# Attention-retention layer with product-key expert lookup over nine token blocks

A Trainium2 kernel in raw Bass, and a series of changes to it. Each change is traced through the code, then its result is given.

The kernel carries nine token blocks (eight of 128 rows and a sample of 64) through norm, input projection, attention and retention, output projection, second norm, query projection and a product-key choice of experts. Expert rows are gathered by the gpsimd queue into a ring of 14 tiles; the vector queue dots the `u` rows with the token and the tensor queue sums the `v` rows in quads of four. `PLAN` lists this expert work as items in one order, and on the scalar, vector and tensor queues a `Threader` interleaves the items of a phase with the block steps at positions that `Pace.slot` computes. The sync queue streams the weights through three `wbuf` slots and loads the token rows and stores the `x1` rows, caches and states. Nothing but counted semaphores orders the queues against each other.

## The inputs

The reference program's inputs, by name, type and shape:

~~~text
x_prompt: float32 [1, 1024, 1024]
x_sample: float32 [1, 64, 1024]
cache_attn_k: float32 [1, 1, 128, 2, 64]
cache_attn_v: float32 [1, 1, 128, 2, 64]
state_ret: float32 [1, 1, 8, 64, 64]
attn_norm_g: float32 [1, 1024]
w_in: float32 [1, 1024, 2816]
attn_sinks: float32 [1, 8]
ret_norm_g: float32 [1, 512]
w_out: float32 [1, 1024, 1024]
ffn_norm_g: float32 [1, 1024]
peer_w_q: float32 [1, 1024, 2048]
peer_sub_keys: float32 [1, 8, 2, 128, 128]
peer_u: float32 [1, 16384, 1024]
peer_v: float32 [1, 16384, 1024]
final_norm_g: float32 [1024]
~~~

## The kernel

This version passes the check below. Parts that the changes do not touch are left out, as marked.

~~~python
from contextlib import ExitStack
import numpy as np
import concourse.bass as bass
from concourse import mybir
ALU = mybir.AluOpType
ACT = mybir.ActivationFunctionType
F32 = mybir.dt.float32
I32 = mybir.dt.int32
U32 = mybir.dt.uint32
AX_X = mybir.AxisListType.X
P = 128
D = 1024
KC = D // P
CHUNK = 64
WINDOW = 128
HD = 64
HEADS = 8
KVH = 2
RH = 8
AW = HEADS * HD
KVW = KVH * HD
RW = RH * HD
IN_W = AW + 2 * KVW + 4 * RW
C_KA, C_VA = AW, AW + KVW
C_QR = AW + 2 * KVW
C_KR, C_VR, C_GT = C_QR + RW, C_QR + 2 * RW, C_QR + 3 * RW
PH = 8
NKEY = 128
TOPK = 16
HC = 2 * PH
EPS = 1e-6
SLOTS = PH * TOPK
PROMPT_BLOCKS = 8
NBLK = PROMPT_BLOCKS + 1
SAMPLE = PROMPT_BLOCKS
MASKED_DIST = 1e30 * 256
WCOLS = 256
N_IN, N_OUT, N_Q = IN_W // WCOLS, D // WCOLS, 2 * PH * 128 // WCOLS
PIECES = N_IN + N_OUT + N_Q
WRING = 3
EARLY = 8
EARLY_LOADS = EARLY + 2
UXBUF = 2
UBUF = 4
VBUF = 5
WORK = 6144
RING = 14
SLOPES = [2.0 ** (-8.0 * (h + 1) / HEADS) for h in range(HEADS)]
def rows(b):
    return CHUNK if b == SAMPLE else P
def u_slots(b):
    return SLOTS // 2 if b == SAMPLE else SLOTS
def u_before(b):
    return SLOTS * b
def v_before(b):
    return P * b
def v_token(b, i):
    groups = rows(b) // 32
    return 32 * (i % groups) + i // groups
PHASES = [
    ([0], []),
    ([1, 2], [(0, None), (None, 0, 0, 64)]),
    ([3, 4], [(1, 0, 64, 128), (2, 1)]),
    ([5, 6], [(3, 2), (4, 3)]),
    ([7, 8], [(5, 4), (6, 5)]),
    ([], [(7, 6), (8, 7), (None, 8)]),
]
def place(b):
    return 2 if b == 0 else next(blocks.index(b) for blocks, _ in PHASES if b in blocks)
def sharing(b):
    return [c for c in range(b + 1) if place(c) == place(b)]
QUAD = 4
PIECE = 16
LEAD = 8
def v_quads(b):
    return rows(b) // QUAD
def quads_before(b):
    return P * b // QUAD
def pieces_before(b):
    return P * b // PIECE
def seg_items(prev, seg):
    (u, v), (first, end) = seg[:2], seg[2:] or (0, P)
    us = [("u", u, k) for k in range(u_slots(u))] if u is not None else []
    vs = [("v", v, k) for k in range(first, min(end, rows(v)))] if v is not None else []
    lead = LEAD if us else 0
    items = [("load", u, 0)] * bool(us) + us[:lead // 2]
    if vs and not first:
        items.append(("spread", v, 0))
    items += us[lead // 2:lead]
    if prev[1] is not None:
        items.append(("final", prev[1], 0))
    if not vs:
        return items + us[lead:] + [("weights", u, 0)]
    at, n = lead, len(vs) // QUAD
    for q in range(n):
        items += vs[QUAD * q:QUAD * q + QUAD]
        through = first // QUAD + q
        piece = through // (PIECE // QUAD) + 1
        if through % (PIECE // QUAD) == 1 and piece * PIECE < rows(v):
            items.append(("spread", v, piece))
        to = min(len(us), lead + -(-len(us) * (q + 1) // n))
        items += us[at:to]
        if us and at < len(us) == to:
            items.append(("weights", u, 0))
        at = max(at, to)
    return items
def plan():
    prev, out = (None, None), []
    for _, segs in PHASES:
        items = []
        for seg in segs:
            items += seg_items(prev, seg)
            u, v = seg[:2]
            prev = (u, v if v is not None and (seg[3:] or (rows(v),))[0] >= rows(v) else None)
        out.append(items)
    out[-1].append(("final", prev[1], 0))
    return out
PLAN = plan()
def gather_order():
    order = {}
    for items in PLAN:
        for kind, b, k in items:
            if kind == "u":
                order["u", u_before(b) + k] = len(order)
            elif kind == "v":
                order["v", v_before(b) + k] = len(order)
    return order
class Pace:
    NORM, PIECE, ATTN, PEER, BEGUN_PEER = 6, 3.6, 55, 105, 58
    SPARE = 6
    def __init__(self, blocks, items):
        g = len(blocks)
        begun = blocks == PHASES[1][0]
        self.slots = len(items)
        at, self.base = 0.0, {}
        for name, width in (("norm1", 0 if begun else g * self.NORM),
                            ("w_in", g * (N_IN - EARLY * begun) * self.PIECE), ("attn", g * self.ATTN),
                            ("w_out", g * N_OUT * self.PIECE), ("norm2", g * self.NORM),
                            ("w_q", g * N_Q * self.PIECE),
                            ("peer", g * (self.BEGUN_PEER if begun else self.PEER))):
            self.base[name] = at
            at += width
        self.total = at
        self.floors = []
        for n, (kind, u, _) in enumerate(items):
            if kind == "load" and u + UXBUF in blocks:
                self.floors.append((self.base["norm2"] + self.NORM * blocks.index(u + UXBUF), n + 1))
        self.done = {"w_in": g * EARLY} if begun else {}
        self.width = {"norm1": self.NORM, "norm2": self.NORM, "attn": self.ATTN,
                      "peer": self.BEGUN_PEER if begun else self.PEER,
                      "w_in": self.PIECE, "w_out": self.PIECE, "w_q": self.PIECE}
    def slot(self, step, n, part=0.0):
        at = self.base[step] + self.width[step] * (n - self.done.get(step, 0) + part)
        n = int(at / self.total * (self.slots - self.SPARE)) if self.slots else 0
        return max([n] + [end for start, end in self.floors if at >= start])
def shape_constants():
    q = np.arange(P)
    k = np.arange(-WINDOW, P)
    qc, kc = q // CHUNK, k // CHUNK
    valid = (kc[None, :] <= qc[:, None]) & (kc[None, :] >= qc[:, None] - WINDOW // CHUNK)
    dist = np.where(valid, np.abs(q[:, None] - k[None, :]), MASKED_DIST).astype(np.float32)
    lg = np.log(1.0 - 2.0 ** (-5.0 - np.arange(RH))).astype(np.float32).astype(np.float64)
    scale = HD ** -0.5
    j, i = np.arange(P)[:, None], np.arange(P)[None, :]
    seen = (j // CHUNK) <= (i // CHUNK)
    decay = np.zeros((P, 2, RH // 2, P))
# ... lines 167 to 178 left out
    iota = np.tile(np.arange(TOPK), (P, 1))
# ... lines 180 to 182 left out
CONST_WIDTHS = [WINDOW + P, RH * P, RH // 2 * P, 2 * RH, RH, TOPK, P]
def hymba_peer_program(nc, x_prompt, x_sample, cache_attn_k, cache_attn_v, state_ret, attn_norm_g, w_in,
# ... lines 185 to 189 left out
    def w_piece(n):
        if n < N_IN:
            view, n = w_views[0], n
        elif n < N_IN + N_OUT:
            view, n = w_views[1], n - N_IN
        else:
            view, n = w_views[2], n - N_IN - N_OUT
        return view[:, :, n * WCOLS:(n + 1) * WCOLS]
    def x_rows(b):
        return x_sample[0] if b == SAMPLE else x_prompt[0, b * P:(b + 1) * P, :]
    def y_rows(b):
        return y_sample[0] if b == SAMPLE else y_prompt[0, b * P:(b + 1) * P, :]
    x1_dram = nc.dram_tensor("x1_scratch", (NBLK, P, D), F32).ap()
    with ExitStack() as ctx:
        def sb(name, shape, dt=F32):
            return ctx.enter_context(nc.sbuf_tensor(name, shape, dt))
        def sem(name):
            return ctx.enter_context(nc.semaphore(name))
# ... lines 208 to 239 left out
        def part(n):
            off[0] += n
            assert off[0] <= WORK
            return work[:, off[0] - n:off[0]]
        KW = WINDOW + P
# ... lines 245 to 294 left out
        ps = ctx.enter_context(nc.psum_tensor("ps", [P, 8, 512], F32))
        B_UX, B_ACC = 4, 6
# ... lines 297 to 346 left out
            def __init__(self, item):
                self.item = item
            def phase(self, n):
                blocks, _ = PHASES[n]
                self.pace, self.todo, self.at = Pace(blocks, PLAN[n]), PLAN[n], 0
            def upto(self, n):
                while self.at < min(n, len(self.todo)):
                    self.item(*self.todo[self.at])
                    self.at += 1
            def step(self, name, n, part=0.0):
                self.upto(self.pace.slot(name, n, part))
            def rest(self):
                self.upto(len(self.todo))
        class Chain:
            def __init__(self, eng, own):
                self.eng, self.own, self.count, self.last = eng, own, {}, None
            def put(self, ins, signal=None):
                signal = signal or self.own
                ins.then_inc(signal, 1)
                self.count[signal.name] = self.count.get(signal.name, 0) + 1
                self.last = (signal, self.count[signal.name])
            def settle(self):
                self.eng.wait_ge(*self.last)
        following = PHASES[1][0]
        early_h = {3: 0, 6: 1}
        order = gather_order()
        gathers = {n: kind for kind, n in order.items()}
        def await_tile(eng, kind, n):
            at = order[kind, n]
            eng.wait_ge(landed[at % RING], 16 * (at // RING + 1))
            return ring[:, at % RING, :]
        def nothing(*_):
            pass
        @block.sync
        def _(sp):
            def load_piece(blocks, n):
                b0, G = blocks[0], len(blocks)
                m = n - WRING
                if m < 0 and b0:
                    sp.wait_ge(q_done, N_Q * b0)
                elif 0 <= m < N_IN:
                    sp.wait_ge(in_done, N_IN * b0 + (m + 1) * G)
                elif N_IN <= m < N_IN + N_OUT:
                    sp.wait_ge(out_done, N_OUT * b0 + (m - N_IN + 1) * G)
                elif m >= 0:
                    sp.wait_ge(q_done, N_Q * b0 + (m - N_IN - N_OUT + 1) * G)
                sp.dma_start(wbuf[:, n % WRING], w_piece(n)).then_inc(w_landed[n % WRING], 16)
            def stream(blocks, ns):
                b0, G = blocks[0], len(blocks)
                for n in ns:
                    m = n - WRING
                    if m < 0:
                        load_piece(blocks, n)
                        continue
                    name, first = (("w_in", 0) if m < N_IN else ("w_out", N_IN) if m < N_IN + N_OUT
                                   else ("w_q", N_IN + N_OUT))
                    if m == N_IN:
                        for g, b in enumerate(blocks):
                            if b >= SAMPLE - 1:
                                th.step("attn", g, 1.0)
                                store_window_and_state(b)
                    if m == N_IN + N_OUT:
                        for g, b in enumerate(blocks):
                            th.step("norm2", g)
                            T = rows(b)
                            sp.wait_ge(x1_ready, N_OUT * b0 + (N_OUT - 1) * G + g + 1)
                            sp.dma_start(x1_dram[b, 0:T, :], x_of[b][0:T, :]).then_inc(x1_stored[place(b)], 16)
                    th.step(name, (m - first) * G + G - 1, 0.5)
                    load_piece(blocks, n)
            def load_x(b):
                g, users = place(b), sharing(b)
                if len(users) > 1:
                    sp.wait_ge(h2_ready, users[-2] + 1)
                    sp.wait_ge(x1_stored[g], 16 * (len(users) - 1))
                sp.dma_start(x_of[b][0:rows(b), :], x_rows(b)).then_inc(x_landed[g], 16)
            def store_window_and_state(b):
                T = rows(b)
                sp.wait_ge(proj_ready, N_IN * NBLK)
                for c, old, dst_p, dst_s in ((C_KA, cache_k, new_k_prompt, new_k_sample),
                                             (C_VA, cache_v, new_v_prompt, new_v_sample)):
                    dst = (dst_s if b == SAMPLE else dst_p)[0, 0].rearrange("t h d -> t (h d)")
                    sp.dma_start(dst[WINDOW - T:WINDOW, :], proj_of[b][0:T, c:c + KVW]).then_inc(side_stored, 16)
                    if b == SAMPLE:
                        sp.wait_ge(cache_in, 64)
                        sp.dma_start(dst[0:WINDOW - T, :], old[T:WINDOW, :]).then_inc(side_stored, 16)
                sp.wait_ge(state_ready, b + 1)
                dst = (new_s_sample if b == SAMPLE else new_s_prompt)[0, 0].rearrange("(a e) d f -> e d a f", e=2)
                for e in range(2):
                    half = slice(HD * e, HD * e + HD)
                    src = state[half, :, half] if b == SAMPLE else state_p[half, :, :]
                    sp.dma_start(dst[e], src).then_inc(side_stored, 16)
            th = Threader(nothing)
            for n_phase, (blocks, _) in enumerate(PHASES):
                th.phase(n_phase)
                th.upto(1)
                G = len(blocks)
                if not G:
                    th.rest()
                    continue
                b0 = blocks[0]
                if b0 == 0:
                    load_x(0)
                    sp.dma_start(const[:], tables).then_inc(consts_in, 16)
                    for t, src in ((g_attn, attn_norm_g[0]), (g_ffn, ffn_norm_g[0]), (g_ret, ret_norm_g[0]),
                                   (sinks, attn_sinks[0]), (g_fin, final_norm_g)):
                        sp.dma_start(t[:], src.partition_broadcast(P)).then_inc(consts_in, 16)
                    sp.dma_start(sims[:, :, :], peer_sub_keys[0].rearrange("h c n d -> n (h c) d")
                                 ).then_inc(keys_in, 16)
                    sp.dma_start(cache_k[:], cache_attn_k[0, 0].rearrange("t h d -> t (h d)")).then_inc(cache_in, 16)
                    sp.dma_start(cache_v[:], cache_attn_v[0, 0].rearrange("t h d -> t (h d)")).then_inc(cache_in, 16)
                    old = state_ret[0, 0].rearrange("(a e) d f -> e d a f", e=2)
                    for e in range(2):
                        half = slice(HD * e, HD * e + HD)
                        sp.dma_start(state_s[half, :, :], old[e]).then_inc(cache_in, 16)
                if b0 == 0:
                    stream(blocks, range(N_IN))
                    for b in following:
                        load_x(b)
                    stream(blocks, range(N_IN, PIECES))
                    stream(following, range(EARLY_LOADS))
                elif blocks == PHASES[1][0]:
                    stream(blocks, range(EARLY_LOADS, PIECES))
                else:
                    stream(blocks, range(WRING))
                    for b in blocks:
                        load_x(b)
                    stream(blocks, range(WRING, PIECES))
                if blocks[-1] == SAMPLE:
                    th.step("peer", G - 1, 0.98)
                    sp.wait_ge(expert_ready, 2 * NBLK)
                    low, high = slice(0, 64), slice(64, 128)
                    for buf, i, cols in ((u_idx, SAMPLE % UBUF, high), (u_gate, SAMPLE % UBUF, high),
                                         (u_x, SAMPLE % UXBUF, slice(0, D))):
                        width = cols.stop - cols.start
                        sp.dma_start(buf[high, i, 0:width], buf[low, i, cols]).then_inc(sample_packed, 16)
                th.rest()
            sp.wait_ge(y_stored, 16 * NBLK)
            sp.wait_ge(side_stored, 16 * 10)
            for b in (0, PROMPT_BLOCKS - 1, SAMPLE):
                sp.wait_ge(x1_stored[place(b)], 16 * len(sharing(b)))
        @block.gpsimd
        def _(pool):
            pool.memset(spread[:], 0.0).then_inc(cleared, 1)
            pool.memset(weight[:], 0.0).then_inc(cleared, 1)
            pool.memset(state[:, :, :], 0.0).then_inc(cleared, 1)
            def gather(at, table, idx):
                if at >= RING:
                    kind, n = gathers[at - RING]
                    if kind == "u":
                        pool.wait_ge(dots_done, n + 1)
                    else:
                        pool.wait_ge(summed, n // QUAD + 1)
                pool.indirect_dma_start(ring[:, at % RING, :], None, table,
                                        bass.IndirectOffsetOnAxis(ap=idx, axis=0)).then_inc(landed[at % RING], 16)
            def item(kind, b, k):
                if kind == "u":
                    i, n = b % UBUF, u_before(b) + k
                    if b == 0 and k == 0:
                        pool.wait_ge(first_experts, 1)
                        pool.wait_ge(x1_stored[place(0)], 16)
                    if k == (SLOTS // 2 if b == 0 else 0):
                        pool.wait_ge(expert_ready, 2 * b + 1)
                        if b == SAMPLE:
                            pool.wait_ge(sample_packed, 48)
                    gather(order["u", n], u_table, u_idx[:, i, k:k + 1])
                elif kind == "v":
                    i, n, t = b % VBUF, v_before(b) + k, v_token(b, k)
                    if k == 0:
                        pool.wait_ge(expertT_ready, b + 1)
                    gather(order["v", n], v_table, v_idx[:, i, t:t + 1])
            th = Threader(item)
            for n_phase, (blocks, _) in enumerate(PHASES):
                th.phase(n_phase)
                th.rest()
        @block.scalar
        def _(act):
            ch = Chain(act, act_step)
            copy = nc.scalar.copy
            def item(kind, b, k):
                if kind == "v" and k == 0:
                    act.wait_ge(x1_stored[place(b)], 16 * len(sharing(b)))
                    if b:
                        act.wait_ge(y_stored, 16 * b)
                    act.dma_start(x1_v[0:rows(b), :], x1_dram[b, 0:rows(b), :]).then_inc(x1_in, 16)
                elif kind == "weights":
                    n = u_slots(b)
# ... lines 533 to 547 left out
                elif kind == "final":
                    final(b)
            def spread_out(v, piece):
                n, groups = pieces_before(v) + piece, rows(v) // 32
                runs = PIECE // groups
                act.wait_ge(weightT_ready, v + 1)
                if n >= 2:
                    act.wait_ge(summed, (n - 1) * PIECE // QUAD)
                else:
                    act.wait_ge(cleared, 3)
# ... lines 558 to 568 left out
            def final(v):
                T = rows(v)
                act.wait_ge(fin_ms, v + 1)
                ch.put(nc.scalar.activation(fin_s[0:T, 2:3], fin_s[0:T, 1:2], ACT.Sqrt), fin_sd)
                act.wait_ge(y_ready, v + 1)
                act.dma_start(y_rows(v), x1_v[0:T, :]).then_inc(y_stored, 16)
            def square_sum(b, g, ms, sd, sq):
                T = rows(b)
                if ch.last:
                    ch.settle()
                ch.put(nc.scalar.activation(junk[0:T, :], x_of[b][0:T, :], ACT.Square,
                                            accum_out=norm_s[0:T, g:g + 1]), sq)
                act.wait_ge(ms, b + 1)
                ch.put(nc.scalar.activation(norm_s[0:T, 4 + g:5 + g], norm_s[0:T, 2 + g:3 + g], ACT.Sqrt), sd)
            def four(bank, T):
                return ps[:, bank, :].rearrange("p (c t) -> p c t", c=4)[:, :, 0:T]
            def squares_1(blocks):
                for g, b in enumerate(blocks):
                    th.step("norm1", g)
                    act.wait_ge(x_landed[place(b)], 16 * len(sharing(b)))
                    if b == 0:
                        act.wait_ge(cleared, 3)
                    square_sum(b, g, ms1_ready, sd1_ready, sq1_ready)
            def h_copied(g, b):
                T = rows(b)
                th.step("norm1", g, 0.5)
                for i in range(2):
                    act.wait_ge(h_tr, 2 * b + i + 1)
                    ch.put(copy(act_of[b][:, 4 * i:4 * i + 4, 0:T], four(i, T)), hT_ready)
            def projected(blocks, pieces):
                G = len(blocks)
                for p in pieces:
                    for g, b in enumerate(blocks):
                        m = p * G + g
                        th.step("w_in", m, 0.5)
                        act.wait_ge(in_done, N_IN * blocks[0] + m + 1)
                        T = rows(b)
                        dst, src = proj_of[b][0:T, p * WCOLS:(p + 1) * WCOLS], ps[0:T, 2 + m % 2, 0:WCOLS]
                        if p < KVH:
                            dst = proj_of[b][0:T, 0:AW].rearrange("p (j v d) -> p j v d", v=KVH, d=HD)[:, :, p, :]
                            src = src.rearrange("p (j d) -> p j d", d=HD)
                        ch.put(copy(dst, src), proj_ready)
            th = Threader(item)
            for n_phase, (blocks, _) in enumerate(PHASES):
                th.phase(n_phase)
                G = len(blocks)
                if not G:
                    th.rest()
                    continue
                b0 = blocks[0]
                begun = blocks == following
                if not begun:
                    squares_1(blocks)
                if b0 == 0:
                    for i in range(4):
                        act.wait_ge(keys_tr, i + 1)
                        ch.put(copy(keysT[:, 4 * i:4 * i + 4, :], four(i, P)), keys_ready)
                    act.wait_ge(cache_tr, 1)
                    ch.put(copy(cache_kT[:], ps[:, 0, 0:P]), keys_ready)
# ... lines 628 to 631 left out
                for g, b in enumerate(blocks):
                    T = rows(b)
# ... lines 634 to 681 left out
                for g, b in enumerate(blocks):
                    th.step("norm2", g)
                    act.wait_ge(x1_ready, N_OUT * b0 + (N_OUT - 1) * G + g + 1)
                    square_sum(b, g, ms2_ready, sd2_ready, sq2_ready)
                for g, b in enumerate(blocks):
                    T = rows(b)
# ... lines 688 to 695 left out
                for p in range(N_Q):
                    for g, b in enumerate(blocks):
                        m = p * G + g
                        th.step("w_q", m, 0.5)
                        act.wait_ge(q_done, N_Q * b0 + m + 1)
                        ch.put(copy(pq_of[b][0:rows(b), p * WCOLS:(p + 1) * WCOLS],
                                    ps[0:rows(b), 2 + m % 2, 0:WCOLS]), q_ready)
                        if b == 0 and m in early_h:
                            h_copied(early_h[m], following[early_h[m]])
                for g, b in enumerate(blocks):
                    T = rows(b)
# ... lines 707 to 709 left out
                    for i in range(4):
                        act.wait_ge(pq_tr, 4 * b + i + 1)
                        ch.put(copy(pqT[:, 4 * i:4 * i + 4, 0:T], four(i, T)), pqT_ready)
                    for i in range(4):
                        act.wait_ge(sims_done, 4 * b + i + 1)
                        ch.put(copy(sims[0:T, 4 * i:4 * i + 4, :], four(i, P)[0:T]), sims_ready)
                    if b == 0:
# ... lines 717 to 724 left out
        def _(dve):
            ch = Chain(dve, vec_step)
            v_ = nc.vector
            def item(kind, b, k):
                if kind == "u":
                    dot(b, k)
                elif kind == "weights":
                    weights(b)
                elif kind == "final":
                    final(b)
            def dot(u, k):
                n = u_before(u) + k
                if k == 0:
                    dve.wait_ge(ux_ready, u + 1)
                    if u:
                        dve.wait_ge(weight_ready, u)
                row = await_tile(dve, "u", n)
                ch.put(v_.tensor_tensor_reduce(out=row, in0=row, in1=ux_ps, scale=1.0, scalar=0.0,
                                               op0=ALU.mult, op1=ALU.add, accum_out=hidden[:, k:k + 1]), dots_done)
# ... lines 744 to 759 left out
            def final(v):
                T = rows(v)
# ... lines 762 to 776 left out
            def norm(b, g, sq, ms, sd, gain, out, out_sem):
                T = rows(b)
                dve.wait_ge(sq, b + 1)
                ch.put(v_.tensor_scalar(norm_s[0:T, 2 + g:3 + g], norm_s[0:T, g:g + 1], 1.0 / D, EPS,
                                        ALU.mult, ALU.add), ms)
                dve.wait_ge(sd, b + 1)
                ch.put(v_.reciprocal(norm_s[0:T, 6 + g:7 + g], norm_s[0:T, 4 + g:5 + g]))
                ch.settle()
                def last():
                    ch.put(v_.scalar_tensor_tensor(out=out[0:T, :], in0=x_of[b][0:T, :],
                                                   scalar=norm_s[0:T, 6 + g:7 + g], in1=gain[0:T, :],
                                                   op0=ALU.mult, op1=ALU.mult), out_sem)
                return last
            def norm_1(blocks):
                for g, b in enumerate(blocks):
                    th.step("norm1", g)
                    last = norm(b, g, sq1_ready, ms1_ready, sd1_ready, g_attn, h_nat, h_ready)
                    if b:
                        dve.wait_ge(h_tr, 2 * b)
                        dve.wait_ge(mix_tr, 2 * blocks[0])
                    last()
            def per_head(ap, T, n):
                return ap[0:T, :].unsqueeze(2).broadcast_to([T, HEADS, n])
            def top16(values, best, where, T, count, tick):
                for half in range(2):
                    out = slice(8 * half, 8 * half + 8)
                    ch.settle()
                    for c in range(count):
                        ch.put(v_.max(best[0:T, c, out], values[0:T, c, :]))
                        tick()
# ... lines 807 to 817 left out
            for n_phase, (blocks, _) in enumerate(PHASES):
                th.phase(n_phase)
                G = len(blocks)
# ... lines 821 to 826 left out
                for g, b in enumerate(blocks):
                    T = rows(b)
                    lo, hi = (WINDOW if b == 0 else 0), WINDOW + T
                    th.step("attn", g, 0.1)
                    dve.wait_ge(proj_ready, N_IN * b0 + (N_IN - 1) * G + g + 1)
                    ch.put(v_.tensor_tensor(k_dec[0:T, :].rearrange("p (h d) -> p h d", h=RH),
                                            proj_of[b][0:T, C_KR:C_KR + RW].rearrange("p (h d) -> p h d", h=RH),
# ... lines 834 to 915 left out
                    ch.settle()
                    th.step("attn", g, 0.85)
                    dve.wait_ge(ctx_done, b + 1)
                    ch.put(v_.tensor_tensor(h_nat[0:T, 0:AW].rearrange("p (h d) -> p h d", h=HEADS),
                                            ps[0:T, 3, :].rearrange("p (h d) -> p h d", h=HEADS),
                                            per_head(rden, T, HD), ALU.mult), mixed_ready)
                for p in range(N_OUT):
                    for g, b in enumerate(blocks):
                        m = p * G + g
                        th.step("w_out", m, 0.5)
                        T = rows(b)
                        dve.wait_ge(out_done, N_OUT * b0 + m + 1)
                        x = x_of[b][0:T, p * WCOLS:(p + 1) * WCOLS]
                        ch.put(v_.tensor_tensor(x, x, ps[0:T, 2 + m % 2, 0:WCOLS], ALU.add), x1_ready)
                for g, b in enumerate(blocks):
                    th.step("norm2", g)
                    last = norm(b, g, sq2_ready, ms2_ready, sd2_ready, g_ffn, u_x[:, b % UXBUF, :], h2_ready)
                    if b >= UXBUF:
                        dve.wait_ge(h2_tr, 2 * (b - UXBUF + 1))
                        dve.wait_ge(ux_ready, b - UXBUF + 1)
                    last()
                if b0 == 0:
                    norm_1(following)
                for g, b in enumerate(blocks):
                    T = rows(b)
                    th.step("peer", g, 0.1)
                    ticks = [0]
                    def tick():
                        ticks[0] += 1
                        if ticks[0] % 4 == 0:
                            th.step("peer", g, 0.1 + 0.6 * ticks[0] / (5 * (HC + PH)))
                    dve.wait_ge(sims_ready, 4 * b + 4)
                    if b >= UBUF:
                        dve.wait_ge(dots_done, u_before(b - UBUF) + u_slots(b - UBUF))
                        dve.wait_ge(weight_ready, b - UBUF + 1)
                    if b:
                        dve.wait_ge(expert_tr, b)
                    for h0, h1 in ((0, PH // 2), (PH // 2, PH)) if b == 0 else ((0, PH),):
                        H, c0, c1, e0, e1 = h1 - h0, 2 * h0, 2 * h1, TOPK * h0, TOPK * h1
                        top16(sims[:, c0:c1, :], top_v[:, c0:c1, :], top_i[:, c0:c1, :], T, 2 * H, tick)
                        ch.settle()
                        ch.put(v_.tensor_copy(top_f[0:T, c0:c1, :], top_i[0:T, c0:c1, :]))
# ... lines 958 to 1011 left out
        def _(pe):
            def item(kind, b, k):
                if kind == "v" and k % QUAD == QUAD - 1:
                    quad(b, k // QUAD)
                elif kind == "weights":
                    pe.wait_ge(weight_ready, b + 1)
                    pe.transpose(ps[:, B_UX, 0:P], weight[:], ident).then_inc(weight_tr, 1)
            def quad(v, q):
                if q == 0 and v:
                    pe.wait_ge(acc_read, v)
                if q % (PIECE // QUAD) == 0:
                    pe.wait_ge(spread_ready, pieces_before(v) + q // (PIECE // QUAD) + 1)
                tokens = [v_token(v, QUAD * q + i) for i in range(QUAD)]
                tiles = [await_tile(pe, "v", v_before(v) + QUAD * q + i) for i in range(QUAD)]
                for c in range(2):
                    for i, (t, tile) in enumerate(zip(tokens, tiles)):
# ... lines 1028 to 1032 left out
                mm.then_inc(summed, 1)
            def transposed(bank, T, src, count, signal, width=P):
                for c in range(count):
                    mm = pe.transpose(ps[0:width, bank, c * P:c * P + T], src(c), ident[0:T, 0:T])
                mm.then_inc(signal, 1)
            def h_transposed(g, b, free, count):
                T = rows(b)
                th.step("norm1", g, 0.5)
                pe.wait_ge(h_ready, b + 1)
                if b:
                    pe.wait_ge(hT_ready, 2 * b)
                    pe.wait_ge(free, count)
                for i in range(2):
                    transposed(i, T, lambda c: h_nat[0:T, (4 * i + c) * P:(4 * i + c + 1) * P], 4, h_tr)
            def project(blocks, grp, pieces):
                G = len(blocks)
                for p in pieces:
                    for g, b in enumerate(blocks):
                        m = p * G + g
                        th.step("w_in", m)
                        pe.wait_ge(hT_ready, 2 * b + 2)
                        if m >= 2:
                            pe.wait_ge(proj_ready, N_IN * blocks[0] + m - 1)
                        product(grp, "w_in", 0, p, m, b, in_done)
            def product(grp, name, first, p, m, b, signal):
                n, T = first + p, rows(b)
                pe.wait_ge(w_landed[n % WRING], 16 * (grp * len(range(n % WRING, PIECES, WRING)) + n // WRING + 1))
                for k in range(KC):
                    if k == KC // 2:
                        th.step(name, m, 0.5)
                    mm = pe.matmul(ps[0:T, 2 + m % 2, 0:WCOLS], act_of[b][:, k, 0:T], wbuf[:, n % WRING, k, :],
                                   start=(k == 0), stop=(k == KC - 1))
                mm.then_inc(signal, 1)
# ... lines 1066 to 1068 left out
            for n_phase, (blocks, _) in enumerate(PHASES):
                th.phase(n_phase)
                G = len(blocks)
# ... lines 1072 to 1090 left out
                for g, b in enumerate(blocks):
                    T = rows(b)
                    lo, hi = (WINDOW if b == 0 else 0), WINDOW + T
                    pr = proj_of[b]
                    th.step("attn", g)
                    pe.wait_ge(proj_ready, N_IN * (b0 + G))
                    if g:
                        pe.wait_ge(mixT_ready, 2 * b)
# ... lines 1099 to 1173 left out
                for p in range(N_OUT):
                    for g, b in enumerate(blocks):
# ... lines 1176 to 1178 left out
                        if m >= 2:
                            pe.wait_ge(x1_ready, N_OUT * b0 + m - 1)
                        product(grp, "w_out", N_IN, p, m, b, out_done)
                for g, b in enumerate(blocks):
                    T = rows(b)
# ... lines 1184 to 1190 left out
                for p in range(N_Q):
                    for g, b in enumerate(blocks):
# ... lines 1193 to 1195 left out
                        if m < 2:
                            pe.wait_ge(x1_ready, N_OUT * (b0 + G))
                        else:
                            pe.wait_ge(q_ready, N_Q * b0 + m - 1)
                        product(grp, "w_q", N_IN + N_OUT, p, m, b, q_done)
                        if b == 0 and m in early_h:
                            h_transposed(early_h[m], following[early_h[m]], h2T_ready, 2)
                for g, b in enumerate(blocks):
                    T = rows(b)
                    th.step("peer", g)
                    pe.wait_ge(q_ready, N_Q * (b0 + G))
                    pe.wait_ge(h2T_ready, 2 * (b0 + G))
                    if b == 0:
                        pe.wait_ge(hT_ready, 2 * (following[-1] + 1))
                    if g:
                        pe.wait_ge(sims_ready, 4 * b)
                        pe.wait_ge(expertT_ready, b)
                    for i in range(4):
                        transposed(i, T, lambda c: pq_of[b][0:T, (4 * i + c) * P:(4 * i + c + 1) * P], 4, pq_tr)
                    pe.wait_ge(pqT_ready, 4 * b + 4)
                    for c in range(HC):
                        mm = pe.matmul(ps[0:T, c // 4, (c % 4) * P:(c % 4 + 1) * P], pqT[:, c, 0:T], keysT[:, c, :],
                                       start=True, stop=True)
                        if c % 4 == 3:
                            mm.then_inc(sims_done, 1)
                    if b == 0:
                        pe.wait_ge(sims_ready, 4)
                        project(following, grp + 1, range(EARLY))
                    th.step("peer", g, 0.95)
# ... lines 1225 to 1228 left out
_INS = ["x_prompt", "x_sample", "cache_attn_k", "cache_attn_v", "state_ret", "attn_norm_g", "w_in", "attn_sinks",
        "ret_norm_g", "w_out", "ffn_norm_g", "peer_w_q", "peer_sub_keys", "peer_u", "peer_v", "final_norm_g"]
_OUTS = [(1, 1024, D), (1, CHUNK, D), (1, 1, WINDOW, KVH, HD), (1, 1, WINDOW, KVH, HD), (1, 1, RH, HD, HD),
         (1, 1, WINDOW, KVH, HD), (1, 1, WINDOW, KVH, HD), (1, 1, RH, HD, HD)]
def kernel(**inputs):
# ... lines 1234 to 1238 left out
    for name, a in feeds:
        arrays[f"in_{name}_dram"] = a
        args.append(nc.dram_tensor(f"in_{name}_dram", a.shape, mybir.dt.from_np(a.dtype), kind="ExternalInput").ap())
    for i, shape in enumerate(_OUTS):
        args.append(nc.dram_tensor(f"out_{i}_dram", shape, F32, kind="ExternalOutput").ap())
# ... lines 1244 to 1247 left out
~~~

## The check

Each version is built for the chip and then run in the instruction-level simulator with its race detector on. The run must end, and the outputs must be finite and agree with the reference within bounds. A version can fail by a data race (a PSUM bank conflict among them), a semaphore race, a deadlock, NaN or inf, wrong values, a read of memory that it has not written, or a refusal by the build. The simulator fills memory that was never written with NaN and refuses most reads of bytes that still belong to an earlier tile.

## Change 1, to the kernel above

~~~diff
--- before.py
+++ after.py
@@ -59,8 +59,8 @@
     return 32 * (i % groups) + i // groups
 PHASES = [
     ([0], []),
-    ([1, 2], [(0, None), (None, 0, 0, 64)]),
-    ([3, 4], [(1, 0, 64, 128), (2, 1)]),
+    ([1, 2], [(0, None), (None, 0)]),
+    ([3, 4], [(1, None), (2, 1)]),
     ([5, 6], [(3, 2), (4, 3)]),
     ([7, 8], [(5, 4), (6, 5)]),
     ([], [(7, 6), (8, 7), (None, 8)]),
@@ -79,12 +79,12 @@
 def pieces_before(b):
     return P * b // PIECE
 def seg_items(prev, seg):
-    (u, v), (first, end) = seg[:2], seg[2:] or (0, P)
+    u, v = seg
     us = [("u", u, k) for k in range(u_slots(u))] if u is not None else []
-    vs = [("v", v, k) for k in range(first, min(end, rows(v)))] if v is not None else []
+    vs = [("v", v, k) for k in range(rows(v))] if v is not None else []
     lead = LEAD if us else 0
     items = [("load", u, 0)] * bool(us) + us[:lead // 2]
-    if vs and not first:
+    if vs:
         items.append(("spread", v, 0))
     items += us[lead // 2:lead]
     if prev[1] is not None:
@@ -94,9 +94,8 @@
     at, n = lead, len(vs) // QUAD
     for q in range(n):
         items += vs[QUAD * q:QUAD * q + QUAD]
-        through = first // QUAD + q
-        piece = through // (PIECE // QUAD) + 1
-        if through % (PIECE // QUAD) == 1 and piece * PIECE < rows(v):
+        piece = q // (PIECE // QUAD) + 1
+        if q % (PIECE // QUAD) == 1 and piece * PIECE < len(vs):
             items.append(("spread", v, piece))
         to = min(len(us), lead + -(-len(us) * (q + 1) // n))
         items += us[at:to]
@@ -110,8 +109,7 @@
         items = []
         for seg in segs:
             items += seg_items(prev, seg)
-            u, v = seg[:2]
-            prev = (u, v if v is not None and (seg[3:] or (rows(v),))[0] >= rows(v) else None)
+            prev = seg
         out.append(items)
     out[-1].append(("final", prev[1], 0))
     return out
@@ -126,7 +124,7 @@
                 order["v", v_before(b) + k] = len(order)
     return order
 class Pace:
-    NORM, PIECE, ATTN, PEER, BEGUN_PEER = 6, 3.6, 55, 105, 58
+    NORM, PIECE, ATTN, PEER = 6, 3.6, 55, 105
     SPARE = 6
     def __init__(self, blocks, items):
         g = len(blocks)
@@ -136,8 +134,7 @@
         for name, width in (("norm1", 0 if begun else g * self.NORM),
                             ("w_in", g * (N_IN - EARLY * begun) * self.PIECE), ("attn", g * self.ATTN),
                             ("w_out", g * N_OUT * self.PIECE), ("norm2", g * self.NORM),
-                            ("w_q", g * N_Q * self.PIECE),
-                            ("peer", g * (self.BEGUN_PEER if begun else self.PEER))):
+                            ("w_q", g * N_Q * self.PIECE), ("peer", g * self.PEER)):
             self.base[name] = at
             at += width
         self.total = at
@@ -146,8 +143,7 @@
             if kind == "load" and u + UXBUF in blocks:
                 self.floors.append((self.base["norm2"] + self.NORM * blocks.index(u + UXBUF), n + 1))
         self.done = {"w_in": g * EARLY} if begun else {}
-        self.width = {"norm1": self.NORM, "norm2": self.NORM, "attn": self.ATTN,
-                      "peer": self.BEGUN_PEER if begun else self.PEER,
+        self.width = {"norm1": self.NORM, "norm2": self.NORM, "attn": self.ATTN, "peer": self.PEER,
                       "w_in": self.PIECE, "w_out": self.PIECE, "w_q": self.PIECE}
     def slot(self, step, n, part=0.0):
         at = self.base[step] + self.width[step] * (n - self.done.get(step, 0) + part)
~~~

The second-stage walk of block 0's `v` rows is moved whole into the phase of blocks 1 and 2, the half-segment handling leaves `seg_items` and `plan`, and `Pace` keeps one `PEER` width. Two things are to be checked: whether `("final", 0, 0)` still falls once, after block 0's last `v` item and before block 1's first, and whether the re-paced items keep a mutually satisfiable order across engines.

`seg_items` emits `("final", prev[1], 0)` only where the preceding segment has a `v`. `(None, 0)` follows `(0, None)`, so it emits none and lists block 0's 128 rows with pieces 0 to 7. `(1, None)` opens the next phase with `prev` = `(None, 0)` and emits `final` 0 behind eight `u` items. `(2, 1)` then sees `prev[1]` as `None`. `final` 0 falls once, behind block 0's row 127 and ahead of block 1's row 0.

Every queue that calls `step` cuts the same list with the same `slot`, which grows with the pace position; `base` and `width` both use `PEER`. Steps wait on steps at equal or earlier positions: `product` and `projected` both stop at `("w_in", m, 0.5)`. Items wait on earlier items or earlier phases: the `u` items of blocks 1 and 2 need `expert_ready` 3 and 5, raised one phase before. Block 4's `u_x` write awaits `ux_ready` 3; `load` 2 is item 131, and `floors` makes `("norm2", 1)` run 132 items first. Block 4's peer step awaits `dots_done` 128, also one phase earlier. No wait points forward.

Verdict: it passes the check.

Result: the version passed the check.

## Change 2, to the kernel above

~~~diff
--- before.py
+++ after.py
@@ -94,9 +94,8 @@
     at, n = lead, len(vs) // QUAD
     for q in range(n):
         items += vs[QUAD * q:QUAD * q + QUAD]
-        through = first // QUAD + q
-        piece = through // (PIECE // QUAD) + 1
-        if through % (PIECE // QUAD) == 1 and piece * PIECE < rows(v):
+        piece = q // (PIECE // QUAD) + 1
+        if q % (PIECE // QUAD) == 1 and piece * PIECE < len(vs):
             items.append(("spread", v, piece))
         to = min(len(us), lead + -(-len(us) * (q + 1) // n))
         items += us[at:to]
~~~

The piece number of a `spread` item, and the bound on it, are now computed from the segment's own `q` and `len(vs)` instead of from `through` and `rows(v)`. Two things are to be checked: whether block 0's two segments together emit each of its eight pieces exactly once and in order, and whether `spread_ready` reaches every count that `quad` awaits.

Block 0's first segment holds rows 0 to 63, so `len(vs)` is 64. It emits piece 0, then pieces 1, 2, 3 at `q` = 1, 5, 9; at `q` = 13, `4 * 16 < 64` is false. The second segment has `first` = 64, so it has no opening `spread`, and its `q` restarts at 0: it names pieces 1, 2, 3 again. Seven items stand where eight are needed, and pieces 4 to 7 never appear.

`quad` counts from the absolute row. Rows 64 to 67 are its `q` = 16, which awaits `spread_ready` 5 after only four `spread` items. In the phase of blocks 3 and 4, row 67 is item 12 and the next `spread` is item 25. The tensor queue's `th.step("w_in", 1)` cuts at int(15.6 / 509.6 * 458) = 14, so it stops in that quad with `in_done` at 33 + 1 = 34. The scalar queue, which owns `spread_out`, cuts at 15 in `projected` and awaits `in_done` 35. Each queue waits for the other. The repeated piece numbers are a second fault, but they lie behind this stop.

Verdict: it deadlocks.

Result: the version deadlocked.

~~~text
DeadlockException: Deadlock detected!
simulate(): machine quiescent with 21 timeline(s) still parked — deadlock:
  core 0 I-11550: parked on SemWait { wait: SyncWait { sync_type: semaphore, id: 120, ant_name: Some("landed6"), wait_mode: sem_ge_imm, wait_value: Some(256), wait_reg: None }, receive_overhead_ns: 7 }
  core 0 I-11552: parked on DeviceAcquire { device: Engine { engine: DVE, component: WAIT_STAGE }, role: OTHER, parts: DeviceParts { mask: 65535, mode: 0 } }
  core 0 I-11554: parked on DeviceAcquire { device: Engine { engine: DVE, component: WAIT_STAGE }, role: OTHER, parts: DeviceParts { mask: 65535, mode: 0 } }
  core 0 I-11556: parked on DeviceAcquire { device: Engine { engine: DVE, component: WAIT_STAGE }, role: OTHER, parts: DeviceParts { mask: 65535, mode: 0 } }
[cut]
~~~

## Change 3, on top of change 1

~~~diff
--- before.py
+++ after.py
@@ -783,10 +783,12 @@
                                                    scalar=norm_s[0:T, 6 + g:7 + g], in1=gain[0:T, :],
                                                    op0=ALU.mult, op1=ALU.mult), out_sem)
                 return last
-            def norm_1(blocks):
+            def norm_1(blocks, later=None):
                 for g, b in enumerate(blocks):
                     th.step("norm1", g)
                     last = norm(b, g, sq1_ready, ms1_ready, sd1_ready, g_attn, h_nat, h_ready)
+                    if g == later:
+                        return last
                     if b:
                         dve.wait_ge(h_tr, 2 * b)
                         dve.wait_ge(mix_tr, 2 * blocks[0])
@@ -931,7 +933,7 @@
                         dve.wait_ge(ux_ready, b - UXBUF + 1)
                     last()
                 if b0 == 0:
-                    norm_1(following)
+                    last_h = norm_1(following, later=1)
                 for g, b in enumerate(blocks):
                     T = rows(b)
                     th.step("peer", g, 0.1)
~~~

`norm_1` takes a `later` index at which it returns the pending `last` closure, and the first phase stores that closure for the second block of `following` in `last_h`. Two things are to be checked: whether `h_ready` reaches the count that `h_transposed` awaits for that block, and whether that block's write to `h_nat` follows the `h_tr` and `mix_tr` counts that free the buffer.

`h_ready` is raised by the closure `last`, one count per block. With `later` = 1, `norm_1(following)` calls it for block 1, which brings the count to 2. For block 2 it returns the closure, and `last_h` is only assigned, never called. The tensor queue finishes `w_q` product 6, which makes `q_done` 7, then runs `h_transposed(1, 2, h2T_ready, 2)`, whose first wait is `h_ready` 3.

The vector queue goes on to block 0's peer step and waits for `sims_ready` 4. Those copies need `sims_done`, from matmuls that the tensor queue issues only after its `w_q` loop, where it is stopped at `m` = 6. The scalar queue stops in `h_copied` for block 2, awaiting `h_tr` 5 with four counts given. The sync queue awaits `q_done` 8 before `following`'s first piece. No queue can raise `h_ready`, so none moves.

The early `return` also stands ahead of `dve.wait_ge(h_tr, 2 * b)` and the `mix_tr` wait, so the closure carries nothing that frees `h_nat`. This second fault is not met, because block 2's write is never issued.

Verdict: it deadlocks.

Result: the version deadlocked.

~~~text
DeadlockException: Deadlock detected!
simulate(): machine quiescent with 17 timeline(s) still parked — deadlock:
  core 0 I-10543: parked on SemWait { wait: SyncWait { sync_type: semaphore, id: 179, ant_name: Some("sims_ready"), wait_mode: sem_ge_imm, wait_value: Some(4), wait_reg: None }, receive_overhead_ns: 11 }
  core 0 I-112: parked on SemWait { wait: SyncWait { sync_type: semaphore, id: 174, ant_name: Some("q_done"), wait_mode: sem_ge_imm, wait_value: Some(8), wait_reg: None }, receive_overhead_ns: 0 }
  core 0 I-15509: parked on SemWait { wait: SyncWait { sync_type: semaphore, id: 140, ant_name: Some("h_ready"), wait_mode: sem_ge_imm, wait_value: Some(3), wait_reg: None }, receive_overhead_ns: 12 }
[cut]
~~~

## Change 4, to the kernel above

~~~diff
--- before.py
+++ after.py
@@ -136,8 +136,7 @@
         for name, width in (("norm1", 0 if begun else g * self.NORM),
                             ("w_in", g * (N_IN - EARLY * begun) * self.PIECE), ("attn", g * self.ATTN),
                             ("w_out", g * N_OUT * self.PIECE), ("norm2", g * self.NORM),
-                            ("w_q", g * N_Q * self.PIECE),
-                            ("peer", g * (self.BEGUN_PEER if begun else self.PEER))):
+                            ("w_q", g * N_Q * self.PIECE), ("peer", g * self.PEER)):
             self.base[name] = at
             at += width
         self.total = at
~~~

The phase total in `Pace` now counts `PEER` for the peer step of blocks 1 and 2, while `self.width` keeps `BEGUN_PEER` for that step. Two things are to be checked: whether the new slot numbers leave every engine's items and steps in an order whose waits can all be met, and whether `floors` still places block 0's `load` ahead of block 2's write to `u_x`.

In the phase of blocks 1 and 2 the peer step starts at 21.6 + 110 + 28.8 + 12 + 57.6 = 230. The total becomes 230 + 210 = 440, while peer positions still advance by 58 per block and end by 346. Positions keep rising from step to step and every queue that calls `step` computes the same ones, so `slot` still cuts the 199 items alike and in order. Waits between steps point to equal or earlier positions, as in `product` and `projected`, which share `("w_in", m, 0.5)`. The items wait on earlier items or on phase 0, as for `expert_ready` 1, `expertT_ready` 1 and `x1_stored[2]` at 16. More items remain behind the last step; `SPARE` already left at least six there.

`load` 0 is item 0, and block 2 has index 1, so `floors` holds the start 160.4 + 6 = 166.4 with end 1. No peer width enters the base of `norm2`. `th.step("norm2", 1)` computes the same 166.4 and meets `at >= start`; its own slot is int(166.4 / 440 * 193) = 72. The `load` therefore precedes the vector queue's wait for `ux_ready` 1 and the write to `u_x`.

Verdict: it passes the check.

Result: the version passed the check.
